# A change to a kernel

A Trainium2 kernel in raw Bass. Each change is traced through the code before it is run; then its result is given, and at the end why.

## The inputs

From the reference program:

~~~python
D_MODEL = 1024
BATCH = 1
SEQ = 512
DEPTH = 1
A_GROUPS = 4
A_GROUP_DIM = 128
A_WIDTH = A_GROUPS * A_GROUP_DIM
CHUNK = 128
N_HEADS = 4
HEAD_DIM = 128
B_WIDTH = N_HEADS * HEAD_DIM
KV_LATENT = 256
ROT_DIM = HEAD_DIM // 4
IDX_HEADS = 4
IDX_DIM = 64
IDX_ROT = IDX_DIM // 4
TOPK_MAX = 256
Q_BLOCK = 128
ROPE_THETA = 500000.0
N_BRANCHES = 2
PEER_HEADS = 8
PEER_KEY_DIM = 256
PEER_HALF = PEER_KEY_DIM // 2
N_KEYS = 128
N_EXPERTS = N_KEYS * N_KEYS
PEER_TOPK = 16
PEER_BLOCK = 128
EPS = 1e-6
SPLITS = (A_WIDTH, A_WIDTH, B_WIDTH, KV_LATENT, IDX_HEADS * IDX_DIM, IDX_DIM, IDX_HEADS, N_BRANCHES * D_MODEL)
IN_WIDTH = sum(SPLITS)
SPLIT_OFFSETS = tuple(int(o) for o in np.cumsum(SPLITS)[:-1])
D_MIX = D_MODEL
NEG = -1e30
FORCE = 1e6
F_FLOOR = 1e-30
NSA_HEADS = 8
NSA_KV_GROUPS = 2
NSA_HD = 64
CMP_LEN = 32
CMP_STRIDE = 16
CMP_HID = 256
SEL_BLOCK = 64
SEL_TOPK = 16
SEL_QBLOCK = 32
WINDOW = 512
WIN_QBLOCK = 128
HG_HEADS = 4
HG_DK = 128
HG_DV = 128
HG_CHUNK = 64
def setup_inputs(seed=0):
    out = dict(first_inputs(seed))
    for name, value in second_inputs(seed + 1).items():
        if name != "x":
            out[name + "_2"] = value
    return out
def setup_inputs(seed=0):
    import zlib
    import numpy as np
    out = dict(_drawn_inputs(seed))
    spreads = {}
    factors = {'norm1_g': 2.828,
     'v_norm_g': 7.087,
     'v_norm_b': 7.105,
     'kv_norm_g': 8.0,
     'q_norm_g': 8.0,
     'k_norm_g': 8.0,
     'norm2_g': 15.238,
     'ffn1_norm_2': 6.747,
     'mix_norm_2': 4.979,
     'cmp_pos_k_2': 200.0,
     'cmp_pos_v_2': 200.0,
     'hgrn_out_norm_2': 25.679,
     'ffn2_norm_2': 25.129,
     'final_norm_2': 21.615}
    for name, (base, spread) in spreads.items():
        noise = np.random.default_rng([zlib.crc32(name.encode()), seed]).standard_normal(out[name].shape)
        drawn = base * np.exp(spread * noise) if base else spread * noise
        out[name] = __import__('jax').numpy.asarray(drawn.astype(out[name].dtype))
    for name, factor in factors.items():
        out[name] = (out[name] * factor).astype(out[name].dtype)
    return out
~~~

## The kernel

This version passes the check below. Parts that the changes do not touch are left out, as marked.

~~~python
from contextlib import ExitStack
import concourse.bass as bass
from concourse import mybir
from concourse.alu_op_type import AluOpType as ALU
ACT = mybir.ActivationFunctionType
AX = mybir.AxisListType
F32 = mybir.dt.float32
F32R = mybir.dt.float32r
I32 = mybir.dt.int32
U32 = mybir.dt.uint32
P = 128
SEQ = 512
D = 1024
KC = D // P
# ... lines 15 to 17 left out
SPARSE = 128
DENSE = SEQ - SPARSE
TOKENS = DENSE // 8
class Chip:
    def __init__(self, nc, ctx):
        self.nc, self.ctx = nc, ctx
    def sb(self, name, shape, dt=F32):
        return self.ctx.enter_context(self.nc.sbuf_tensor(name, shape, dt, align_bytes=256 if dt == F32R else 32))
    def ps(self, name, shape, dt=F32):
        return self.ctx.enter_context(self.nc.psum_tensor(name, shape, dt))
    def sem(self, name):
        return self.ctx.enter_context(self.nc.semaphore(name))
def clear_semaphores(nc, sems, no_gpsimd_drain=False):
    with nc.Block(no_gpsimd_drain=no_gpsimd_drain) as block:
        @block.sync
        def _(sp):
            numbers = sorted(s.num for s in sems)
            begin = 0
            for i in range(1, len(numbers) + 1):
                if i == len(numbers) or numbers[i] != numbers[i - 1] + 1:
                    sp.sem_clear(range(numbers[begin], numbers[i - 1] + 1))
                    begin = i
def three_products(pe, out, w_high, w_low, x_high, x_low, first, last, skip=False):
# ... lines 41 to 46 left out
        self.raw = c.sb("first_raw", [P, PANEL])
        self.landed = c.sem("first_landed")
# ... lines 49 to 56 left out
        self.landed = [c.sem("gain_landed0"), c.sem("gain_landed1")]
# ... lines 58 to 65 left out
        self.hT, self.hi, self.lo, self.ahead = hT, hi, lo, ahead
        self.gain, self.gain_landed, self.gain_count = gain
        self.high, self.split = self.sems = [c.sem(f"{name}_plain_high"), c.sem(f"{name}_plain_split")]
# ... lines 69 to 79 left out
    def low_part(self, eng, kc):
        eng.wait_ge(self.high, kc + 1)
        eng.scalar_tensor_tensor(self.lo[:, kc, :], self.hT[:, kc, :], self.gain[:, kc:kc + 1],
                                 self.hi[:, kc, :].bitcast(F32), ALU.mult, ALU.subtract).then_inc(self.split, 1)
class FirstPanel:
    def __init__(self, c, name, first, hi, lo, high, split):
        self.first, self.turn, self.hi, self.lo, self.high, self.split = first, first.loads, hi, lo, high, split
# ... lines 87 to 91 left out
    def low_part(self, dve):
        dve.wait_ge(self.begun, 1)
        dve.tensor_tensor(self.lo[:, :PIECE], self.first.raw[:, :PIECE], self.hi[:, :PIECE].bitcast(F32), ALU.subtract
                          ).then_inc(self.begun_low, 1)
        dve.wait_ge(self.high, 1)
        dve.tensor_tensor(self.lo[:, PIECE:], self.first.raw[:, PIECE:], self.hi[:, PIECE:].bitcast(F32), ALU.subtract
                          ).then_inc(self.split, 1)
# ... lines 99 to 141 left out
    def tensor(self, pe):
        pe.wait_ge(self.ones_ready, 1)
        pe.wait_ge(self.sq_added, KC - 1)
        pe.matmul(self.sum_ps[:], self.ones[:], self.stat[:, 1, :], start=True, stop=True
                  ).then_inc(self.sum_ready, 1)
# ... lines 147 to 150 left out
def ffn_stage(nc, first, name, hT, plain, up_w, down_w, norm_g, then_load=None, final=None, spare=None, then_plain=None):
    R = 3
    x_hi, x_lo = plain.hi, plain.lo
    n_up, n_hid = up_w.shape[0], up_w.shape[0] // 2
    n_all = n_up + n_hid
    with ExitStack() as ctx:
        c = Chip(nc, ctx)
        raw = c.sb(f"{name}_raw", [P, R, PANEL])
# ... lines 159 to 167 left out
        banks = [c.ps(f"{name}_bank{f}", [P, SEQ]) for f in range(KC)]
        u_ps = [banks[4:6], banks[6:8]]
        norm = NormStage(c, name, hT, norm_g, banks[0], scaled[:, 0], prod, c.sb(f"{name}_stat", [P, 2, SEQ]))
        landed = [c.sem(f"{name}_landed{s}") for s in range(R)]
# ... lines 172 to 178 left out
        if final is not None:
# ... lines 180 to 185 left out
            squared, summed, mean, root, inverse, spread_done, normed, stored, const = final_sems = [
# ... lines 187 to 197 left out
        def low_part(dve, k):
            dve.wait_ge(high, k + 1)
            dve.tensor_tensor(lo[:, k % R, :], raw_of(k), hi[:, k % R, :].bitcast(F32), ALU.subtract
                              ).then_inc(split, 1)
# ... lines 202 to 375 left out
        self.raw, self.hi, self.lo = raw, hi, lo
class PanelStream:
# ... lines 378 to 389 left out
        self.landed = [c.sem(f"{name}_landed{s}") for s in range(RING)]
        self.stored = [c.sem(f"{name}_stored{s}") for s in range(2)]
        self.high, self.split, self.product, self.active = (
            c.sem(f"{name}_{x}") for x in ("high", "split", "product", "active"))
        self.sems = [*self.landed, *self.stored, self.high, self.split, self.product, self.active]
    def take_banks(self, c, name):
        self.ps = [c.ps(f"{name}_ps{s}", [P, SEQ]) for s in range(2)]
# ... lines 397 to 399 left out
    def load(self, sp, g, k, free=True):
# ... lines 401 to 416 left out
    def sync(self, sp):
        self.start_store(sp)
        groups = self.n // RING
        for k in range(RING):
            self.load(sp, 0, k)
        self.sync_groups(sp, 0, groups - 1)
        for k in range(RING):
            self.store(sp, groups - 1, k)
        self.wait_stored(sp, self.n)
# ... lines 426 to 438 left out
    def scalar(self, act, g, k, ends):
        if not ends or g * RING + k + 2 < self.n:
            self.high_part(act, g, k + 2)
        s = k % 2
        act.wait_ge(self.product, g * RING + (k + 1 + RING))
        act.wait_ge(self.stored[s], g * (RING // 2 * 16) + 16 * (k // 2 + 1))
        act.activation(self.out[:, s, :], self.ps[s][:], self.function).then_inc(self.active, 1)
    def low(self, eng, g, k):
# ... lines 447 to 450 left out
    def tensor(self, pe, g, k, part=slice(0, KC)):
        s = k % RING
        if part.start == 0:
            pe.wait_ge(self.split, g * RING + (k + 1 + RING))
            pe.wait_ge(self.active, g * RING + (k + 1))
        for kc in range(part.start, part.stop):
            cols = slice(kc * P, (kc + 1) * P)
            last = three_products(pe, self.ps[k % 2][:], self.hi[:, s, cols], self.lo[:, s, cols],
                                  self.x_hi[:, kc, :], self.x_lo[:, kc, :], kc == 0, kc == KC - 1)
        if part.stop == KC:
            last.then_inc(self.product, 1)
class Attention:
    def __init__(self, c, name, units, ident, banks=2):
        self.units, self.ident, self.banks = units, ident, banks
# ... lines 465 to 480 left out
    def vector(self, dve, beside=None):
        n = len(self.units)
        for i in range(n + 3):
            if i < n:
# ... lines 485 to 488 left out
                dve.tensor_tensor_reduce(out=self.biased[:, i % 2, :w], in0=self.s_ps[i % 2][:, :w], in1=u["bias"],
                                         scale=1.0, scalar=-3.0e38, op0=ALU.add, op1=ALU.max,
                                         accum_out=self.top[:, i:i + 1]).then_inc(self.maxed, 1)
                dve.wait_ge(self.maxed, i + 1)
                dve.tensor_scalar(self.shift[:, i:i + 1], self.top[:, i:i + 1], -u["scale"], None, ALU.mult
                                  ).then_inc(self.shifted, 1)
# ... lines 495 to 504 left out
                    dve.tensor_tensor(inverse, inverse, u["gate"], ALU.mult).then_inc(self.gated, 1)
# ... lines 506 to 514 left out
    def scalar(self, act, beside=None):
        n = len(self.units)
        for i in range(n + 1):
            if i < n:
                w = self.units[i]["width"]
                act.wait_ge(self.shifted, i + 1)
                if i >= 2:
                    act.wait_ge(self.turned, i - 1)
                act.activation(self.probs[:, i % 2, :w], self.biased[:, i % 2, :w], ACT.Exp, scale=self.units[i]["scale"],
                               bias=self.shift[:, i:i + 1], accum_out=self.total[:, i:i + 1]
                               ).then_inc(self.exped, 1)
            if i >= 1:
                j, w = i - 1, self.units[i - 1]["width"]
                act.wait_ge(self.turned, j + 1)
                if j >= 2:
                    act.wait_ge(self.weighted, j - 1)
                act.copy(self.probsT[:, j % 2, :w], self.t_ps[j % self.banks][:, :w]).then_inc(self.copied, 1)
            if beside is not None:
                beside(i)
    def tensor(self, pe, beside=None, between=None):
        n = len(self.units)
        for i in range(n + 2):
            if i < n:
                u = self.units[i]
                if i >= 2:
                    pe.wait_ge(self.maxed, i - 1)
                pe.matmul(self.s_ps[i % 2][:, :u["width"]], u["q"], u["k"], start=True, stop=True
                          ).then_inc(self.scored, 1)
            if between is not None:
                between(i)
            if 1 <= i <= n:
                j = i - 1
                pe.wait_ge(self.exped, j + 1)
                if j >= self.banks:
                    pe.wait_ge(self.copied, j - self.banks + 1)
                for b in range(self.units[j]["width"] // P):
                    cols = slice(b * P, (b + 1) * P)
                    last = pe.transpose(self.t_ps[j % self.banks][:, cols], self.probs[:, j % 2, cols], self.ident[:])
                last.then_inc(self.turned, 1)
            if beside is not None:
                beside(i)
            if i >= 2:
                j = i - 2
                u = self.units[j]
                pe.wait_ge(self.copied, j + 1)
                if j >= 2:
                    pe.wait_ge(self.stored, j - 1)
                blocks = u["width"] // P
                for b in range(blocks):
                    last = pe.matmul(self.o_ps[j % 2][:, :u["dv"]], self.probsT[:, j % 2, b * P:(b + 1) * P],
                                     u["v"](b), start=b == 0, stop=b == blocks - 1)
                last.then_inc(self.weighted, 1)
def norm_and_project(nc, first, name, hT, x_hi, x_lo, gain, w, dst, plain, then_load=None, x_landed=None, ring=None,
                     lent=None):
    n = w.shape[0]
    R, BANKS = RING, 6
    with ExitStack() as ctx:
# ... lines 572 to 574 left out
            tiles = [c.sb(f"{name}_{x}", [P, own, PANEL], dt) for x, dt in (("raw", F32), ("hi", F32R), ("lo", F32R))]
# ... lines 576 to 580 left out
        ps = [c.ps(f"{name}_ps{i}", [P, SEQ]) for i in range(BANKS)]
        norm = NormStage(c, name, hT, gain, c.ps(f"{name}_sum", [P, SEQ]), c.sb(f"{name}_sq", [P, 2, SEQ]),
                         c.sb(f"{name}_xn", [P, 2, SEQ]), c.sb(f"{name}_stat", [P, 2, SEQ]))
        landed = [c.sem(f"{name}_landed{s}") for s in range(R)]
        high, split, product, taken = named = [c.sem(f"{name}_{x}") for x in ("high", "split", "product", "taken")]
# ... lines 586 to 595 left out
        def low_part(dve, k):
            dve.wait_ge(high, k + 1)
            dve.tensor_tensor(lo[k % R], raw_of(k), hi[k % R].bitcast(F32), ALU.subtract
                              ).then_inc(split, 1)
# ... lines 600 to 692 left out
def project_onto(nc, first, name, x_hi, x_lo, w, hT, then_load, plain):
    n, R, BANKS = w.shape[0], RING, 4
    with ExitStack() as ctx:
        c = Chip(nc, ctx)
        raw = c.sb(f"{name}_raw", [P, R, PANEL])
        hi = c.sb(f"{name}_hi", [P, R, PANEL], F32R)
        lo = c.sb(f"{name}_lo", [P, R, PANEL], F32R)
        ps = [c.ps(f"{name}_ps{i}", [P, SEQ]) for i in range(BANKS)]
        landed = [c.sem(f"{name}_landed{s}") for s in range(R)]
        high, split, product, taken = named = [c.sem(f"{name}_{x}") for x in ("high", "split", "product", "taken")]
# ... lines 703 to 731 left out
                def low_part(k):
                    dve.wait_ge(high, k + 1)
                    dve.tensor_tensor(lo[:, k % R, :], raw_of(k), hi[:, k % R, :].bitcast(F32), ALU.subtract
                                      ).then_inc(split, 1)
# ... lines 736 to 761 left out
N_HEADS = 4
# ... lines 763 to 765 left out
TILES = SEQ // P
# ... lines 767 to 770 left out
U0, V0, Q0, C0, QI0, KI0, WI0 = 0, 4, 8, 12, 14, 16, 17
# ... lines 772 to 784 left out
        self.landed, self.positions = c.sem("m1_small"), c.sem("m1_positions")
# ... lines 786 to 798 left out
class Gates:
# ... lines 800 to 802 left out
        self.raw = c.sb("gs_raw", [P, 2, PANEL])
        self.hi = c.sb("gs_hi", [P, 2, PANEL], F32R)
        self.lo = c.sb("gs_lo", [P, 2, PANEL], F32R)
        self.landed = [c.sem(f"gs_landed{s}") for s in range(2)]
        self.high, self.split, self.product, self.evicted = named = [c.sem(f"gs_{x}") for x in (
            "high", "split", "product", "evicted")]
        self.sems = [*self.landed, *named]
# ... lines 810 to 826 left out
    def low(self, pool, k):
# ... lines 828 to 836 left out
        last = three_products(pe, ps[k % 2][:], self.hi[:, k % 2, cols], self.lo[:, k % 2, cols],
                              self.x_hi[:, kc, :], self.x_lo[:, kc, :], kc == 0, kc == KC - 1)
# ... lines 839 to 848 left out
def prepare_and_select(nc, smalls, gs, gs_stored, proj, kT, vv, wi, ident, select, ya_hi, ya_lo):
    with ExitStack() as ctx:
# ... lines 851 to 870 left out
        turned = c.sb("m1_turned", [P, SEQ])
        banks = [c.ps(f"m1_bank{i}", [P, SEQ]) for i in range(4)]
        gs_ps = [c.ps(f"gs_ps{i}", [P, SEQ]) for i in range(2)]
        job_banks = [c.ps(f"m1_job{i}", [P, SEQ]) for i in range(2)]
        S = {x: c.sem(f"m1_{x}") for x in (
            "const", "masked", "gelu", "vt", "ln_var", "ln_sd", "vnorm", "seq", "sq", "job", "took", "ms", "root", "rstd",
            "half", "angle", "sines", "normed", "off", "centred", "gated", "low", "z", "relu", "added", "causal", "scored", "copied")}
# ... lines 878 to 891 left out
        with nc.Block() as block:
# ... lines 893 to 938 left out
            def _(act):
# ... lines 940 to 992 left out
                act.copy(kT[:], bank("k")[:]).then_inc(S["copied"], 1)
# ... lines 994 to 996 left out
                act.wait_ge(job, NUM["vv"] + 1)
                act.copy(vv[:].rearrange("p t n -> p (t n)"), bank("vv")[:]).then_inc(S["copied"], 1)
# ... lines 999 to 1010 left out
            def _(dve):
# ... lines 1012 to 1039 left out
                def rope(x, tile, kind):
                    take(x)
                    then(dve.tensor_tensor(tile, tile, cos[kind][:], ALU.mult))
                    dve.tensor_tensor(turned[:], bank(x)[:], sin[kind][:], ALU.mult).then_inc(took, 1)
                    dve.wait_ge(took, TOOK[x])
                    then(dve.tensor_tensor(tile, tile, turned[:], ALU.add))
                def score(n):
# ... lines 1047 to 1052 left out
                    else:
                        dve.wait_ge(S["added"], n)
                        dve.scalar_tensor_tensor(select[:, t, :w], relu[:, n % 4, :w], wi[:, t, h:h + 1],
                                                 select[:, t, :w], ALU.mult, ALU.add).then_inc(S["added"], 1)
# ... lines 1057 to 1065 left out
                def value(t):
                    dve.wait_ge(S["centred"], t + 1)
                    then(dve.tensor_tensor(vn[:, t, :], vn[:, t, :], vg[:], ALU.mult))
                    dve.tensor_tensor(vn[:, t, :], vn[:, t, :], vb[:], ALU.add).then_inc(S["vnorm"], 1)
                def gated(g):
                    dve.wait_ge(S["z"], g + 1)
                    dve.tensor_tensor(proj[:, U0 + g, :], proj[:, U0 + g, :], banks[g][:], ALU.mult
                                      ).then_inc(S["gated"], 1)
# ... lines 1074 to 1082 left out
                dve.tensor_scalar(wi[:], bank("wi")[:].rearrange("p (t n) -> p t n", t=TILES)[:, :, 0:IDX_HEADS],
                                  float(IDX_HEADS) ** -0.5, None, ALU.mult).then_inc(took, 1)
# ... lines 1085 to 1089 left out
                dve.tensor_scalar(sd[:], mv[:, :, 1], EPS, None, ALU.add).then_inc(S["ln_var"], 1)
# ... lines 1091 to 1172 left out
            def _(pe):
# ... lines 1174 to 1212 left out
                def gating(g):
                    pe.matmul(banks[g][:], ones[0:1, :], bs[:, g, :].unsqueeze(1).broadcast_to([1, TILES, P]),
                              start=True, stop=False, skip_group_check=True)
                    for t in range(TILES):
                        last = pe.matmul(banks[g][:, t * P:(t + 1) * P], vn[:, t, g * P:(g + 1) * P], wsT[:, g, :],
# ... lines 1218 to 1225 left out
                for t in range(TILES):
                    for f in range(4):
                        last = pe.transpose(banks[t][:, f * P:(f + 1) * P], proj[:, V0 + f, t * P:(t + 1) * P],
# ... lines 1229 to 1243 left out
                pe.wait_ge(S["sq"], 2 + N_HEADS)
                sums(bank("sums")[:, :TILES], (0, 1))
                for h in range(N_HEADS):
# ... lines 1247 to 1267 left out
                start("vv")
                for t in range(TILES):
                    for k in range(2):
                        last = pe.matmul(bank("vv")[:, t * P:(t + 1) * P], proj[:, C0 + k, t * P:(t + 1) * P],
# ... lines 1272 to 1277 left out
                pe.wait_ge(S["sq"], 3 + N_HEADS)
                finish(sums(bank("sum_k"), (2 + N_HEADS,)))
                parts(2)
                pe.wait_ge(S["normed"], 2)
                turn("rot_q0", R128, proj[:, Q0, :])
# ... lines 1283 to 1286 left out
                pe.wait_ge(S["normed"], 2 + N_HEADS - 1)
                turn("rot_q1", R128, proj[:, Q0 + 1, :])
                parts(6)
                turn("rot_q2", R128, proj[:, Q0 + 2, :])
                parts(6)
                pe.wait_ge(S["normed"], 2 + N_HEADS)
                turn("rot_k", R128, kT[:])
                parts(6)
                turn("rot_q3", R128, proj[:, Q0 + 3, :])
                parts(5)
                pe.wait_ge(S["masked"], 1)
                pe.wait_ge(S["vnorm"], TILES)
                gating(0)
                parts(5)
                gating(1)
                parts(5)
                gating(2)
                parts(5)
# ... lines 1305 to 1356 stand in the diff
    with ExitStack() as ctx:
        c = Chip(nc, ctx)
        raw = c.sb("mg_raw", [P, R, PANEL])
        hi = c.sb("mg_hi", [P, R, PANEL], F32R)
        lo = c.sb("mg_lo", [P, R, PANEL], F32R)
        gate = c.sb("mg_gate", [P, G, 2, SEQ])
        m = c.sb("mg_m", [P, 2, SEQ])
        pa, pb = ([c.ps(f"mg_{x}{i}", [P, SEQ]) for i in range(2)] for x in ("pa", "pb"))
# ... lines 1365 to 1378 stand in the diff
            eng.wait_ge(S["high"], k + 1)
            eng.tensor_tensor(lo[:, k % R, :], raw_of(k), hi[:, k % R, :].bitcast(F32), ALU.subtract).then_inc(done, 1)
# ... lines 1381 to 1396 stand in the diff
                def high(k):
                    act.wait_ge(landed[k % R], 16 * (k // R + min(k % R, 1)))
                    if k >= R:
                        act.wait_ge(S["product"], k - R + 1)
                    act.copy(hi[:, k % R, :], raw_of(k)).then_inc(S["high"], 1)
                def gated(n):
                    act.wait_ge(gate_landed[n % G], 16 * (n // G + 1))
                    act.activation(gate[:, n % G], gate[:, n % G], ACT.Sigmoid).then_inc(S["gated"], 1)
                panel0.high_part(act)
                high(1)
                gated(0)
                for n in range(KC):
                    high(n + 2)
                    if n + 1 < KC:
                        gated(n + 1)
                    act.wait_ge(S["merged"], n + 1)
                    act.copy(m_hi[:, n, :], m[:, n % 2, :]).then_inc(S["m_high"], 1)
                plain.wait_gain(act)
                for f in range(KC):
                    if KC + f + 2 < n_all:
                        high(KC + f + 2)
                    if 1 <= f <= plain.ahead:
                        act.wait_ge(S["taken"], f)
# ... lines 1420 to 1430 stand in the diff
                    dve.wait_ge(S["gated"], n + 1)
                    dve.tensor_tensor(now[:, 0, :], now[:, 0, :], pa[n % 2][:], ALU.mult).then_inc(S["a"], 1)
                    dve.tensor_tensor(now[:, 1, :], now[:, 1, :], pb[n % 2][:], ALU.mult).then_inc(S["b"], 1)
                    dve.wait_ge(S["a"], n + 1)
                    dve.wait_ge(S["b"], n + 1)
                    if n >= 2:
                        dve.wait_ge(S["m_split"], n - 1)
                    dve.tensor_tensor(m[:, n % 2, :], now[:, 0, :], now[:, 1, :], ALU.add
                                      ).then_inc(S["merged"], 1)
                    dve.wait_ge(S["m_high"], n + 1)
                    dve.tensor_tensor(m_lo[:, n, :], m[:, n % 2, :], m_hi[:, n, :].bitcast(F32), ALU.subtract
                                      ).then_inc(S["m_split"], 1)
                plain.wait_gain(dve)
                for f in range(KC):
                    if POOL_LOWS <= KC + f + 2 < n_all:
                        low_part(dve, KC + f + 2, S["late_split"])
                    if f:
                        plain.low_part(dve, f - 1)
                    dve.wait_ge(S["product"], KC + f + 1)
                    dve.tensor_tensor(hT[:, f, :], hT[:, f, :], ps[f % BANKS][:], ALU.add).then_inc(S["taken"], 1)
            @block.tensor
            def _(pe):
                for n in range(KC):
                    if n >= 2:
                        pe.wait_ge(S["merged"], n - 1)
                    if n:
                        wait_low(pe, n)
                    for out, y_hi, y_lo, at in ((pa[n % 2], ya_hi, ya_lo, 0), (pb[n % 2], yb_hi, yb_lo, 4)):
                        for i in range(4):
                            if n == 0:
                                panel0.wait_low(pe, at + i)
                            cols = slice((at + i) * P, (at + i + 1) * P)
                            last = three_products(pe, out[:], hi[:, n % R, cols], lo[:, n % R, cols],
                                                  y_hi[:, i, :], y_lo[:, i, :], i == 0, i == 3)
                    last.then_inc(S["product"], 1)
                for f in range(KC):
# ... lines 1467 to 1470 left out
                    for kc in range(KC):
                        if f == 0:
                            pe.wait_ge(S["m_split"], kc + 1)
                        cols = slice(kc * P, (kc + 1) * P)
                        last = three_products(pe, ps[f % BANKS][:], hi[:, k % R, cols], lo[:, k % R, cols],
                                              m_hi[:, kc, :], m_lo[:, kc, :], kc == 0, kc == KC - 1)
                    last.then_inc(S["product"], 1)
    clear_semaphores(nc, [*landed, *gate_landed, *S.values(), *panel0.sems])
def first_mixer(nc, first, gains, x_landed, hT, x_hi, x_lo, s_hi, s_lo, d, then_plain):
    with ExitStack() as ctx:
        ya_hi, ya_lo, yb_hi, yb_lo = s_hi[:, :4, :], s_lo[:, :4, :], s_hi[:, 4:, :], s_lo[:, 4:, :]
        with ExitStack() as inner:
            c = Chip(nc, inner)
            proj = c.sb("m1_proj", [P, N_PROJ1, SEQ])
            plain = Plain(c, "p1", hT, gains.of("norm1_g"), s_hi, s_lo, 0)
            kT = c.sb("m1_kT", [P, SEQ])
            vv = c.sb("m1_vv", [P, TILES, P])
            wi = c.sb("m1_wi", [P, TILES, IDX_HEADS])
            ident = c.sb("m1_ident", [P, P])
            select = proj[:, V0:V0 + TILES, :]
            gs_out = c.sb("gs_out", [P, 2, SEQ])
            gs_stored = [c.sem(f"gs_stored{s}") for s in range(2)]
            with ExitStack() as preparing:
                gs = Gates(Chip(nc, preparing), first, d["w_gates"], x_hi, x_lo, gs_out, d["gates"])
                smalls = Smalls(Chip(nc, preparing))
# ... lines 1496 to 1501 left out
                prepare_and_select(nc, smalls, gs, gs_stored, proj, kT, vv, wi, ident, select, ya_hi, ya_lo)
                clear_semaphores(nc, gs.sems)
            def wait_gates_and_load(sp):
                for s in range(2):
                    sp.wait_ge(gs_stored[s], 16 * gs.n // 2)
                first.load(sp, d["w_merge"][0])
            attend_selected(nc, proj, kT, vv, select, ident, yb_hi, yb_lo, wait_gates_and_load)
            clear_semaphores(nc, gs_stored)
        m_hi, m_lo = (Chip(nc, ctx).sb(x, [P, KC, SEQ], F32R) for x in ("m_hi", "m_lo"))
        merge_and_project(nc, first, d["w_merge"], d["gates"], d["w_o"], hT,
                          lambda sp: first.load(sp, d["peer_wq"][0]), ya_hi, ya_lo, yb_hi, yb_lo, m_hi, m_lo, then_plain)
PEER_HEADS = 8
N_KEYS = 128
PEER_TOPK = 16
# ... lines 1516 to 1518 left out
def route_tokens(nc, stream, units, qT, keys, keys_landed, iota, packed, chosen, parted):
    with ExitStack() as ctx:
        c = Chip(nc, ctx)
        ident = c.sb("rt_ident", [P, P])
# ... lines 1523 to 1530 left out
        place = c.sb("rt_place", [P, PEER_HEADS, PEER_TOPK], U32)
# ... lines 1532 to 1539 left out
        banks = [c.ps(f"rt_bank{i}", [P, SEQ]) for i in range(4)]
# ... lines 1541 to 1543 left out
        EXPS_AT, TURN_AT = share // 4, share * 2 // 3
        S = {x: c.sem(f"rt_{x}") for x in ("const", "scored", "copied", "searched", "seq", "shifted",
                                           "exped", "resulted", "turned", "stored", "listed")}
        with nc.Block() as block:
# ... lines 1548 to 1566 left out
            def _(pe):
                pe.wait_ge(keys_landed, 16)
                pe.wait_ge(S["const"], 2)
                def turn(t):
                    pe.wait_ge(S["resulted"], t + 1)
                    if t >= 1:
                        pe.wait_ge(S["stored"], t)
# ... lines 1574 to 1576 left out
                    last.then_inc(S["turned"], 1)
# ... lines 1578 to 1626 left out
            def _(dve):
# ... lines 1628 to 1645 left out
                def keep(t):
                    dve.wait_ge(S["turned"], t + 1)
                    cols = slice(t * P, (t + 1) * P)
                    dve.tensor_copy(packed[:, :, cols], out_ps[:, :3 * P].rearrange("p (i t) -> p i t", i=3)
                                    ).then_inc(S["stored"], 1)
                def list_chosen():
                    dve.wait_ge(S["resulted"], 1)
                    row, col, gate = (result[:SPARSE, i].rearrange("p h k -> p (h k)") for i in range(3))
# ... lines 1654 to 1658 left out
                    dve.tensor_copy(listed[:, 2, :].bitcast(F32), gate).then_inc(S["listed"], 2)
# ... lines 1660 to 1696 left out
                dve.wait_ge(S["stored"], TILES)
    clear_semaphores(nc, [*S.values(), keys_landed])
def build_routing(nc, stream, done, iota, packed, routing, load_ahead):
# ... lines 1700 to 1706 left out
    with ExitStack() as ctx:
# ... lines 1708 to 1712 left out
        banks = [c.ps(f"br_bank{i}", [P, 4, N_KEYS]) for i in range(4)]
        stream.take_banks(c, "bs")
        S = {x: c.sem(f"br_{x}") for x in ("picked", "hots", "product", "taken", "stored0", "stored1")}
        stored = [S["stored0"], S["stored1"]]
        with nc.Block() as block:
# ... lines 1718 to 1729 left out
            def _(dve):
                dve.sem_inc(S["picked"], 2)
                dve.sem_inc(S["hots"], 2)
                def body(it, o, step, n, k):
# ... lines 1734 to 1737 left out
                    dve.wait_ge(S["product"], n + 1)
# ... lines 1739 to 1751 left out
                pe.sem_inc(S["product"], 2)
# ... lines 1753 to 1793 left out
        self.unit = c.sb("cb_unit", [P, RING, DENSE])
# ... lines 1795 to 1798 left out
        self.sems = [*self.b_landed, *self.h_landed, *self.r_landed]
def combine_experts(nc, stream, ahead, hT, hidden, routing, chosen, parted, table, gathered, down_w, then_load, then_plain):
# ... lines 1801 to 1803 left out
    with ExitStack() as ctx:
# ... lines 1805 to 1808 left out
        unit, route = ahead.unit, ahead.route
# ... lines 1810 to 1826 left out
        with nc.Block(no_gpsimd_drain=True) as block:
# ... lines 1828 to 2017 left out
NSA_HEADS = 8
NSA_GROUPS = 2
NSA_HD = 64
CMP_LEN = 32
CMP_STRIDE = 16
# ... lines 2023 to 2028 left out
HQ, HF, HI, HG = 0, 4, 8, 12
# ... lines 2030 to 2036 left out
def project_and_compress(nc, first, gain, hT, plain, d, proj, hg, f, qp, rstd, vsel, vwin, gates, o_tok, ident, far):
    scale = float(NSA_HD) ** -0.5
    NB = CMP_BLOCKS
    BOTH = NSA_GROUPS * NB
    R = 3
# ... lines 2042 to 2048 left out
    TURN_AT = {6: (0, 1), 7: (2, 3)}
# ... lines 2050 to 2052 left out
    with ExitStack() as ctx:
        c = Chip(nc, ctx)
        raw = c.sb("p_raw", [P, R, PANEL])
        hi = c.sb("p_hi", [P, R, PANEL], F32R)
        lo = c.sb("p_lo", [P, R, PANEL], F32R)
# ... lines 2058 to 2079 left out
        S = {x: c.sem(f"cp_{x}") for x in (
            "high", "split", "product", "taken",
            "w", "hturned", "hidden", "const", "scaling", "biases", "turned", "copied", "gates", "gated", "blocks",
            "part_used", "hid", "gelu", "kc", "kcopied", "scored", "seq", "shifted", "exped", "weights", "pturned", "pcopied",
            "out", "stored", "lb", "lb_shift", "lb_exp", "sig", "nsig", "silu", "f", "key", "query")}
        landed = [c.sem(f"p_landed{i}") for i in range(R)]
        panel0 = FirstPanel(c, "p2", first, hi[:, 0, :], lo[:, 0, :], S["high"], S["split"])
        parts_landed = [c.sem(f"cp_part_landed{i}") for i in range(N_PARTS)]
        z, q, gate = (hg[:, x:x + 4, :] for x in (HF, HQ, HG))
# ... lines 2089 to 2101 left out
        with nc.Block() as block:
# ... lines 2103 to 2313 left out
            def _(dve):
# ... lines 2315 to 2319 left out
                def low_part(k):
                    dve.wait_ge(S["high"], k + 1)
                    dve.tensor_tensor(lo[:, k % R, :], raw_of(k), hi[:, k % R, :].bitcast(F32), ALU.subtract
                                      ).then_inc(S["split"], 1)
# ... lines 2324 to 2331 left out
                def fill_blocks(kv):
                    dve.wait_ge(S["taken"], kv + 1)
                    tile = (KCMP, VCMP)[kv]
                    for a in range(2):
                        tokens = proj[:, tile, CMP_STRIDE * a:CMP_STRIDE * (a + NB)]
                        place = pos[:, kv, CMP_STRIDE * a:CMP_STRIDE * (a + 1)]
# ... lines 2338 to 2346 left out
                def shift(t):
# ... lines 2348 to 2351 left out
                    for g in range(NSA_GROUPS):
                        heads = slice(4 * g, 4 * g + 4)
# ... lines 2354 to 2368 left out
                    dve.tensor_copy(o_tok[:, t, :], o_ps[:]).then_inc(S["stored"], 1)
# ... lines 2370 to 2454 left out
def attend_and_recur(nc, att, c, w_hg, then_load, proj, hg, f, qp, rstd, ident, out_norm, o_tok, x_hi, x_lo):
    HT = HG_HEADS * TILES // 2
    n_units = len(att.units)
    R, N_LAST = 2, len(HG_LAST)
    FROM = 4
    raw = c.sb("hp_raw", [P, R, PANEL])
    hi = c.sb("hp_hi", [P, R, PANEL], F32R)
    lo = c.sb("hp_lo", [P, R, PANEL], F32R)
    panel_ps = c.ps("hp_ps", [P, SEQ])
    landed = [c.sem(f"hp_landed{i}") for i in range(R)]
    kr, q, inp, gate = (hg[:, x:x + 4, :] for x in (HF, HQ, HI, HG))
# ... lines 2466 to 2476 left out
    ps = [c.ps(f"hg_ps{i}", [P, SEQ]) for i in range(2)]
    S = {x: c.sem(f"hg_{x}") for x in (
        "high", "split", "product", "taken", "gate", "gain", "zeros", "masks", "v_turned", "v_copied", "paired", "same", "scored", "doubled", "keys_doubled", "masked",
        "k_turned", "k_copied", "added", "state", "whole", "squared", "mean", "root", "inverse", "normed",
        "y_turned", "y", "y_high", "y_low", "o_turned", "o_high", "o_low")}
# ... lines 2482 to 2504 left out
    with nc.Block() as block:
# ... lines 2506 to 2538 left out
            def low_part(k):
                pool.wait_ge(S["high"], k + 1)
                pool.tensor_tensor(lo[:, k % R, :], raw[:, k % R, :], hi[:, k % R, :].bitcast(F32), ALU.subtract
                                   ).then_inc(S["split"], 1)
# ... lines 2543 to 2550 left out
        def _(pe):
# ... lines 2552 to 2658 left out
            def beside(i):
                if 0 <= i - V_AT < TILES:
                    turn_values(i - V_AT)
                if 0 <= i - SAME_AT < 4:
                    same_token(i - SAME_AT)
                if level_of(i):
                    level(*level_of(i))
                if i in K_AT:
                    turn_keys(K_AT.index(i))
                if i in WRITE_AT:
                    write(WRITE_AT.index(i))
                if i in TILE_AT:
                    whole_tile(TILE_AT.index(i))
                if 0 <= i - Y_AT < TILES:
                    turn_result(i - Y_AT)
                if i in O_AT:
                    turn_attended(O_AT.index(i))
# ... lines 2676 to 2678 left out
        def _(act):
# ... lines 2680 to 2695 left out
            def beside(i):
                if i in cast_at:
                    high_part(cast_at.index(i))
                if 0 <= i - 1 - V_AT < TILES:
                    t = i - 1 - V_AT
                    act.wait_ge(S["v_turned"], t + 1)
                    act.copy(v_tok[:, t, :], ps[t % 2][:]).then_inc(S["v_copied"], 1)
                if i - 1 in K_AT:
                    t = K_AT.index(i - 1)
                    act.wait_ge(S["k_turned"], t + 1)
                    act.copy(k_tok[t], ps[BANK_OF_K[t]][:]).then_inc(S["k_copied"], 1)
                if i - 1 in TILE_AT:
                    square(TILE_AT.index(i - 1))
                if i == MEAN_AT:
                    act.wait_ge(S["taken"], N_LAST)
                    act.activation(flat(gate), flat(gate), ACT.Silu).then_inc(S["gate"], 1)
                    act.wait_ge(S["mean"], 1)
                    act.activation(root[:], root[:], ACT.Sqrt).then_inc(S["root"], 1)
                if 0 <= i - 2 - Y_AT < TILES:
                    t = i - 2 - Y_AT
                    at = slice(t * P, (t + 1) * P)
                    act.wait_ge(S["y"], t + 1)
                    act.copy(y_hi[:, :, at], y[:, :, at]).then_inc(S["y_high"], 1)
                if i - 1 in O_AT:
                    high_attended(O_AT.index(i - 1))
# ... lines 2721 to 2743 left out
            def place(m, e):
                size = 1 << m
                shape = [P, HT, P // 2 // size, size]
                dve.wait_ge(S["masks"], 2 * m + 3)
                if m:
                    dve.wait_ge(S["masked"], 2 * (m - 1) + e + 1)
                else:
                    dve.wait_ge(S["same"], 2 * e + 2)
                to = pairs[:, e * HT:(e + 1) * HT, :].rearrange("p a (b two i) -> p a b two i", two=2, i=size)
                mask = masks[:, m].bitcast(U32).rearrange("p (b i) -> p b i", i=size).unsqueeze(1)
                dve.copy_predicated(to[:, :, :, 1, :], mask.broadcast_to(shape),
                                    ps[e][:].rearrange("p (a b i) -> p a b i", a=HT, i=size)).then_inc(S["masked"], 1)
# ... lines 2756 to 2789 left out
            def beside(i):
                if 0 <= i - 1 - SAME_AT < 4:
                    if i - 1 == SAME_AT:
                        dve.wait_ge(S["zeros"], 1)
                    place_same(i - 1 - SAME_AT)
                if level_of(i - 1):
                    double(*level_of(i - 1))
                    place(*level_of(i - 1))
                if i in last_of:
                    take(last_of.index(i))
                if i - 1 in WRITE_AT:
                    step(WRITE_AT.index(i - 1))
                if i == MEAN_AT:
                    dve.wait_ge(S["squared"], TILES)
                    dve.tensor_scalar(root[:], squares[:], 1.0 / P, EPS, ALU.mult, ALU.add).then_inc(S["mean"], 1)
                if i == MEAN_AT + 1:
                    dve.wait_ge(S["root"], 1)
                    dve.reciprocal(inverse[:], root[:]).then_inc(S["inverse"], 1)
                    dve.wait_ge(S["inverse"], 1)
                    dve.wait_ge(S["gain"], 16)
                    dve.wait_ge(S["gate"], 1)
                if 0 <= i - MEAN_AT - 2 < TILES:
                    norm(i - MEAN_AT - 2)
                if 0 <= i - 1 - Y_AT < TILES:
                    gated(i - 1 - Y_AT)
                if 0 <= i - 3 - Y_AT < TILES:
                    low_result(i - 3 - Y_AT)
                if i - 2 in O_AT:
                    low_attended(O_AT.index(i - 2))
# ... lines 2819 to 2835 left out
        def unit(t, h, branch):
            part = slice(h // 4 * NSA_HD, (h // 4 + 1) * NSA_HD)
            w, at = (t + 1) * P, (TILES - 1 - t) * P
            keys, values = ((KSEL, vsel), (KWIN, vwin))[branch - 1]
            return dict(q=proj[part, NQ0 + h % 4, t * P:(t + 1) * P], k=proj[part, keys, :w], width=w,
                        bias=far[:, at:at + w], v=lambda b: values[:, b, part], dv=NSA_HD, add=True,
                        gate=gates[:, t, 3 * h + branch:3 * h + branch + 1], scale=float(NSA_HD) ** -0.5 * slope_of(h),
                        out=o_tok[:, t, h * NSA_HD:(h + 1) * NSA_HD])
# ... lines 2844 to 2904 left out
def laid_out(inputs):
    import numpy as np
    I = {k: np.asarray(v) for k, v in inputs.items()}
# ... lines 2908 to 2966 left out
~~~

## The check

Each version is built for the chip and then run in the instruction-level simulator with its race detector on. The run must end, and the outputs must be finite and agree with the reference within bounds. A version can fail by a data race, a semaphore race, a deadlock, NaN or inf, wrong values, a read of memory that it has not written, or a refusal by the build. The simulator fills memory that was never written with NaN and refuses most reads of bytes that still belong to an earlier tile. The race detector takes semaphore waits and drains, with what follows from them, as order. Queue order serves between TensorE's matmuls and transposes, except in the row-tile case below; on another engine it does not order a compute instruction's write after an earlier compute instruction's read, whatever the distance. It also counts as data races, when nothing orders them, two engines on one PSUM bank and 32-partition quadrant, reads included; two matmuls from different row tiles of one tiling mode into one bank and quadrant; and two Pool instructions in which different Q7 cores both read or both write the same 16 partitions, the cores being counted from each operand's start partition. A wait on an engine's compute instruction covers its earlier compute instructions. Most reads of SBUF or PSUM bytes last written under another tensor's name are refused, padding included.

## Change 1, to the kernel above

~~~diff
--- before.py
+++ after.py
@@ -1305,52 +1305,71 @@
                 gating(3)
                 parts(gs.n * KC - at[0])
     clear_semaphores(nc, [*S.values(), smalls.landed, smalls.positions])
-def turn_to_features(nc, name, tok, n, hi, lo, ident):
+def attend_selected(nc, proj, kT, vv, select, ident, yb_hi, yb_lo, then_load):
     with ExitStack() as ctx:
         c = Chip(nc, ctx)
-        banks = [c.ps(f"{name}_bank{i}", [P, SEQ]) for i in range(4)]
-        turned, high, low = (c.sem(f"{name}_{x}") for x in ("turned", "high", "low"))
+        yb = c.sb("yb", [P, TILES, N_HEADS * P])
+        def unit(t, h):
+            w = (t + 1) * P
+            return dict(q=proj[:, Q0 + h, t * P:(t + 1) * P], k=kT[:, :w], width=w, bias=select[:, t, :w],
+                        v=lambda b: vv[:, b, :], dv=P, gate=None, add=False, scale=float(P) ** -0.5,
+                        out=yb[:, t, h * P:(h + 1) * P])
+        att = Attention(c, "att1", [unit(t, h) for t in range(TILES) for h in range(N_HEADS)],
+                        ident)
+        banks = [c.ps(f"yb_turn{i}", [P, SEQ]) for i in range(2)]
+        turned, high, low = named = [c.sem(f"yb_{x}") for x in ("turned", "high", "low")]
+        TURN_AT = {N_HEADS * t + 7: t for t in range(TILES - 1)}
+        LAST = TILES - 1
+        def place(x, t, heads=slice(0, N_HEADS)):
+            return x[:, heads, t * P:(t + 1) * P]
+        def of_bank(t, heads=slice(0, N_HEADS)):
+            return banks[t % 2][:].rearrange("p (h s) -> p h s", s=P)[:, heads]
         with nc.Block() as block:
+            block.sync(then_load)
             @block.tensor
             def _(pe):
-                for f in range(n):
-                    if f >= 4:
-                        pe.wait_ge(low, f - 3)
-                    for t in range(TILES):
-                        last = pe.transpose(banks[f % 4][:, t * P:(t + 1) * P], tok[:, t, f * P:(f + 1) * P],
-                                            ident[:])
-                    last.then_inc(turned, 1)
+                def beside(i):
+                    if i in TURN_AT:
+                        t = TURN_AT[i]
+                        pe.wait_ge(att.stored, N_HEADS * (t + 1))
+                        if t >= 2:
+                            pe.wait_ge(low, t - 1)
+                        for h in range(N_HEADS):
+                            last = pe.transpose(banks[t % 2][:, h * P:(h + 1) * P], yb[:, t, h * P:(h + 1) * P], ident[:])
+                        last.then_inc(turned, 1)
+                att.tensor(pe, beside)
+                pe.wait_ge(low, LAST - 1)
+                for h in range(N_HEADS):
+                    pe.wait_ge(att.stored, N_HEADS * LAST + h + 1)
+                    pe.transpose(banks[LAST % 2][:, h * P:(h + 1) * P], yb[:, LAST, h * P:(h + 1) * P], ident[:]
+                                 ).then_inc(turned, 1)
             @block.scalar
             def _(act):
-                for f in range(n):
-                    act.wait_ge(turned, f + 1)
-                    act.copy(hi[:, f, :], banks[f % 4][:]).then_inc(high, 1)
+                def beside(i):
+                    if i - 1 in TURN_AT:
+                        t = TURN_AT[i - 1]
+                        act.wait_ge(turned, t + 1)
+                        act.copy(place(yb_hi, t), of_bank(t)).then_inc(high, 1)
+                att.scalar(act, beside)
+                for h in range(N_HEADS):
+                    one = slice(h, h + 1)
+                    act.wait_ge(turned, LAST + h + 1)
+                    act.copy(place(yb_hi, LAST, one), of_bank(LAST, one)).then_inc(high, 1)
             @block.vector
             def _(dve):
-                for f in range(n):
-                    dve.wait_ge(high, f + 1)
-                    dve.tensor_tensor(lo[:, f, :], banks[f % 4][:], hi[:, f, :].bitcast(F32), ALU.subtract
-                                      ).then_inc(low, 1)
-    clear_semaphores(nc, [turned, high, low])
-def attend_selected(nc, proj, kT, vv, select, ident, yb_hi, yb_lo, then_load):
-    with ExitStack() as outer:
-        yb = Chip(nc, outer).sb("yb", [P, TILES, N_HEADS * P])
-        with ExitStack() as ctx:
-            c = Chip(nc, ctx)
-            def unit(t, h):
-                w = (t + 1) * P
-                return dict(q=proj[:, Q0 + h, t * P:(t + 1) * P], k=kT[:, :w], width=w, bias=select[:, t, :w],
-                            v=lambda b: vv[:, b, :], dv=P, gate=None, add=False, scale=float(P) ** -0.5,
-                            out=yb[:, t, h * P:(h + 1) * P])
-            att = Attention(c, "att1", [unit(t, h) for t in range(TILES) for h in range(N_HEADS)],
-                            ident)
-            with nc.Block() as block:
-                block.sync(then_load)
-                block.scalar(att.scalar)
-                block.vector(att.vector)
-                block.tensor(att.tensor)
-            clear_semaphores(nc, att.sems)
-        turn_to_features(nc, "yb_turn", yb, N_HEADS, yb_hi, yb_lo, ident)
+                def beside(i):
+                    if i - 2 in TURN_AT:
+                        t = TURN_AT[i - 2]
+                        dve.wait_ge(high, t + 1)
+                        dve.tensor_tensor(place(yb_lo, t), of_bank(t), place(yb_hi, t).bitcast(F32), ALU.subtract
+                                          ).then_inc(low, 1)
+                att.vector(dve, beside)
+                for h in range(N_HEADS):
+                    one = slice(h, h + 1)
+                    dve.wait_ge(high, LAST + h + 1)
+                    dve.tensor_tensor(place(yb_lo, LAST, one), of_bank(LAST, one), place(yb_hi, LAST, one).bitcast(F32),
+                                      ALU.subtract).then_inc(low, 1)
+        clear_semaphores(nc, [*att.sems, *named])
 def merge_and_project(nc, first, w_merge, gates, w_o, hT, then_load, ya_hi, ya_lo, yb_hi, yb_lo, m_hi, m_lo, plain):
     n_all, R, G, BANKS = 2 * KC, RING, 3, 4
     POOL_LOWS = KC + 2
@@ -1365,14 +1384,16 @@
         ps = [c.ps(f"wo_ps{i}", [P, SEQ]) for i in range(BANKS)]
         landed = [c.sem(f"mg_landed{i}") for i in range(R)]
         gate_landed = [c.sem(f"mg_gate_landed{i}") for i in range(G)]
-        S = {x: c.sem(f"mg_{x}") for x in ("high", "split0", "pool_split", "late_split", "product", "gated", "a", "b",
+        S = {x: c.sem(f"mg_{x}") for x in ("high", "split0", "early_split", "pool_split", "late_split", "product", "gated", "a", "b",
                                            "merged", "m_high", "m_split", "taken")}
         panel0 = FirstPanel(c, "mg", first, hi[:, 0, :], lo[:, 0, :], S["high"], S["split0"])
         def raw_of(k):
             return raw[:, k % R, :] if k else first.raw[:]
         def wait_low(eng, k):
-            if k < POOL_LOWS:
-                eng.wait_ge(S["pool_split"], k)
+            if k == 1:
+                eng.wait_ge(S["early_split"], 1)
+            elif k < POOL_LOWS:
+                eng.wait_ge(S["pool_split"], k - 1)
             else:
                 eng.wait_ge(S["late_split"], k - POOL_LOWS + 1)
         def low_part(eng, k, done):
@@ -1381,16 +1402,17 @@
         with nc.Block() as block:
             @block.sync
             def _(sp):
-                for k in range(n_all):
+                def load_gates(n):
+                    if n >= G:
+                        sp.wait_ge(S["merged"], n - G + 1)
+                    sp.dma_start(gate[:, n % G], gates[2 * n:2 * n + 2].rearrange("n p s -> p n s")
+                                 ).then_inc(gate_landed[n % G], 16)
+                for k in range(1, n_all):
                     if k > R:
                         wait_low(sp, k - R)
-                    if k:
-                        sp.dma_start(raw[:, k % R, :], w_merge[k] if k < KC else w_o[k - KC]).then_inc(landed[k % R], 16)
-                    if k < KC:
-                        if k >= G:
-                            sp.wait_ge(S["merged"], k - G + 1)
-                        sp.dma_start(gate[:, k % G], gates[2 * k:2 * k + 2].rearrange("n p s -> p n s")
-                                     ).then_inc(gate_landed[k % G], 16)
+                    sp.dma_start(raw[:, k % R, :], w_merge[k] if k < KC else w_o[k - KC]).then_inc(landed[k % R], 16)
+                    if k <= KC:
+                        load_gates(k - 1)
                 then_load(sp)
             @block.scalar
             def _(act):
@@ -1420,11 +1442,12 @@
                         plain.high_part(act, f - 1)
             @block.gpsimd
             def _(pool):
-                for k in range(1, POOL_LOWS):
+                for k in range(2, POOL_LOWS):
                     low_part(pool, k, S["pool_split"])
             @block.vector
             def _(dve):
                 panel0.low_part(dve)
+                low_part(dve, 1, S["early_split"])
                 for n in range(KC):
                     now = gate[:, n % G]
                     dve.wait_ge(S["product"], n + 1)
~~~

### Trace

1. Hunks in order.
 - `turn_to_features` goes away, with its four banks and its `turned`, `high`, `low` semaphores.
 - `attend_selected` now holds `yb`, the `Attention` object, two banks `yb_turn0/1` and new `turned`, `high`, `low`. The turning of `yb` into `yb_hi`/`yb_lo` moves into `beside` callbacks at `TURN_AT`, plus a per-head tail for tile `LAST` = 3.
 - `merge_and_project` gains the semaphore `early_split`, and `wait_low` is renumbered.
 - Its sync loop starts at k = 1 and loads gate k-1 after panel k.
 - The Pool loop starts at 2, and Vector takes panel 1's low part.

2. PSUM count. `Attention` indexes `s_ps[i % 2]`, `t_ps[j % self.banks]` with `banks=2`, and `o_ps[j % 2]`, which is six banks. Two `[P, SEQ]` fp32 tiles of 2 KiB each make eight, the number per partition. The Trainium skill's PSUM page gives eight banks, so the count is exactly full. SBUF `yb` has its former size. Its lifetime now coincides with the rest of the attention tiles, as it already did.

3. `TURN_AT`: `N_HEADS * t + 7` for t = 0, 1, 2 gives {7: 0, 11: 1, 15: 2}, with n = 16 units. TensorE's loop runs i = 0..17, Scalar's 0..16, Vector's 0..18. Scalar acts at 8, 12, 16 and Vector at 9, 13, 17. All are in range. The tail of `Attention.vector`, where `stored` is incremented and `beside` called, is left out.

4. Is there a deadlock at TensorE i = 7? It waits `att.stored >= 4`. Unit 3's `weighted` is issued at i = 5, since j = i - 2. Vector's loop of n + 3 trips points to a store of unit j at about trip j + 3, so unit 3 at trip 6, which needs scores already issued by TensorE at i = 6. Scalar at i = 8 waits `turned >= 1`, from TensorE i = 7. Vector at trip 9 waits `high >= 1`, from Scalar i = 8. At i = 15, TensorE waits `stored >= 12` and `low >= 1`, the latter given at Vector's trip 9. No cycle shows in the printed lines.

5. Bank reuse for tiles 0 to 2. Tile 0 uses bank 0, tile 1 bank 1, tile 2 bank 0 again. Tile 2's transposes follow `pe.wait_ge(low, t - 1)` = 1, so Vector's read of tile 0 is over, and that read followed `high >= 1`, after Scalar's. In one tile, all four transposes come before one `turned` increment, then Scalar, then Vector. The chain TensorE, Scalar, Vector is serial on each bank, closed by `dve.wait_ge(high, t + 1)`.

6. The tail, tile 3, bank `LAST % 2` = 1. The entry wait is `pe.wait_ge(low, LAST - 1)` = 2, meaning tiles 0 and 1 are subtracted, so bank 1's earlier readers are finished. Counts: `turned` is 3 on entry; head h raises it to 4 + h, and Scalar waits `LAST + h + 1` = 4 + h. `high` matches the same way. The numbers close with no missed increment.

7. Does anything separate the engines within bank 1 in the tail? TensorE head h waits only for `att.stored >= 13 + h`, then writes columns h*128..h*128+127 of bank 1 on all 128 partitions. Scalar head 0 runs `act.copy(place(yb_hi, LAST, one), of_bank(LAST, one))` after `turned >= 4`, reading columns 0..127 of the same bank and all four quadrants.
 TensorE head 1's transpose waits `stored >= 14`. That increment comes from Vector's `att.vector`, whose `beside` waits on `high` reach only 3 (t = 2). The copy that raises `high` to 4 is therefore not before `stored` 14, nor before 15 or 16. Conversely Scalar's head 0 copy waits for `turned` 4, which is before head 1's transpose. So that read and that write have no order in either direction.

8. Could disjoint columns excuse it? The skill's PSUM page says the hazard goes by bank and 32-partition quadrant, not by address, and that two engines there at once raise a collision, disjoint columns included. The check counts it too. The suspicion stands.

9. The same tail has a second pair. Vector head 0 waits `high >= 4` and reads `of_bank(LAST, one)` columns 0..127; Scalar head 1 waits `turned >= 5` and reads columns 128..255 of bank 1. Neither waits on the other: Scalar's tail never waits on `low`. Read against read of two engines in one bank counts as well. TensorE heads 1 to 3 likewise have no wait on `low` beyond 2, though heads up to 3 are ordered before Vector's subtractions only by their own `turned`; Vector head 0 against TensorE head 3 is ordered through `stored` 16 on Vector's queue at most from the other side, so it stays weaker evidence than step 7.

10. The removed function's order: it put four transposes of feature f before one `turned`, with `dve.wait_ge(high, f + 1)` after Scalar, and bank f to itself. Splitting one bank among four independent handshakes is what lost that whole-bank separation.

11. Operands: `place` gives [128, 4, 128], matching `of_bank`; Scalar writes fp32r `yb_hi`, and Vector's subtraction has one PSUM input, `yb_hi` being SBUF. Legal. `clear_semaphores` covers `att.sems` and `named`.

12. `merge_and_project` counts. Pool does k = 2..9, so `pool_split` reaches 8; `wait_low(k)` for k = 2 asks 1 and for k = 9 asks 8. k = 1 asks `early_split >= 1`, raised by Vector's `low_part(dve, 1, ...)`. That waits `high >= 2`, from `panel0.high_part` and `high(1)`, neither waiting on Vector's merge loop. Late ones are unaltered. `early_split` is in `S`, hence cleared.

13. Sync loop: gates n = 0..7 at k = 1..8. At k = 4, n = 3 waits `merged >= 1`; that needs panel 0, `high(2)` and gates 0 and 1, all loaded at k <= 2. At k = 8, n = 7 waits `merged >= 5`, whose needs reach Scalar's `high(6)` and gate 5, loaded at k = 6. Slot `gate[:, n % G]` is reused after `merged`, so after its last reader. Panel slot 1 is reloaded behind `early_split`. This half closes.

14. Ranking: the only fault found is the bank 1 conflict in the tail, between TensorE's transpose of head h + 1 and Scalar's copy of head h, and between Scalar and Vector reads. It is missing order rather than a matter of data, and it comes before any value check. The forecast is a data race reported on `yb_turn1`.

Verdict before the run: it fails with a data race (chance of passing: 4 in 100).

### Result

The version failed with a data race.

~~~text
PsumBankConflict: PSUM bank conflict (core 0): Activation READ(yb_turn1) and the earlier PE WRITE(yb_turn1) both use PSUM bank 7, partitions 0-31, and nothing orders them: the earlier instruction is PE instruction #1049 and engine Activation is only synchronized with PE instructions through #1048.
Prior Instruction I-2423 :  PE Matmult wait:S[att1_stored]>=14 out=[dt.float32@yb_turn1_set+128:[[512, 128], [1, 128]]] in=[dt.float32@m1_ident_set:[[128, 128], [1, 128]], dt.float32@yb_set+1664:[[2048, 128], [1, 128]]] start_tensor_calc=True stop_tensor_calc=True is_transpose=True tile_size=(128, 128) tile_position=(0, 0)  update:S[yb_turned]++1
Current Instruction I-2529 : ACT TensorCopy wait:S[yb_turned]>=4 out=[dt.float32r@s_hi_set+2432:[[4096, 128], [1, 128]]] in=[dt.float32@yb_turn1_set:[[512, 128], [1, 128]]]  update:S[yb_high]++1
~~~

## Trying a fix

Step 7 found it: PE #1049, waiting `att1_stored` 14, is head 1's transpose at `yb_turn1+128`; the ACT copy at `yb_turned` 4 is head 0's. Step 9's ACT/DVE reads share the slip. Heads must alternate banks, each reuse waiting on `low`, which cures both and keeps the overlap.

~~~diff
--- before.py
+++ after.py
@@ -1339,8 +1339,8 @@
                         last.then_inc(turned, 1)
                 att.tensor(pe, beside)
-                pe.wait_ge(low, LAST - 1)
                 for h in range(N_HEADS):
+                    pe.wait_ge(low, LAST + h - 1)
                     pe.wait_ge(att.stored, N_HEADS * LAST + h + 1)
-                    pe.transpose(banks[LAST % 2][:, h * P:(h + 1) * P], yb[:, LAST, h * P:(h + 1) * P], ident[:]
+                    pe.transpose(banks[(LAST + h) % 2][:, h * P:(h + 1) * P], yb[:, LAST, h * P:(h + 1) * P], ident[:]
                                  ).then_inc(turned, 1)
             @block.scalar
@@ -1355,5 +1355,5 @@
                     one = slice(h, h + 1)
                     act.wait_ge(turned, LAST + h + 1)
-                    act.copy(place(yb_hi, LAST, one), of_bank(LAST, one)).then_inc(high, 1)
+                    act.copy(place(yb_hi, LAST, one), of_bank(LAST + h, one)).then_inc(high, 1)
             @block.vector
             def _(dve):
@@ -1368,5 +1368,5 @@
                     one = slice(h, h + 1)
                     dve.wait_ge(high, LAST + h + 1)
-                    dve.tensor_tensor(place(yb_lo, LAST, one), of_bank(LAST, one), place(yb_hi, LAST, one).bitcast(F32),
+                    dve.tensor_tensor(place(yb_lo, LAST, one), of_bank(LAST + h, one), place(yb_hi, LAST, one).bitcast(F32),
                                       ALU.subtract).then_inc(low, 1)
         clear_semaphores(nc, [*att.sems, *named])
~~~

Heads 0 and 2 use bank 1, heads 1 and 3 bank 0. The waits on `low` for 2, 3, 4, 5 cover the previous subtraction on each bank, so PE, ACT and DVE take each bank in turn. Head 2's wait needs only head 0's chain, and head 3's only head 1's, so no cycle arises. No bank or semaphore is added. The remaining risk is a hidden fault in left-out lines of `Attention` or in `merge_and_project`, which the first failure stopped short of testing. Chance of passing: 88 in 100.

The patched version passed the check.

The pass confirms that the bank conflict is gone and that no second fault shows in the simulator; the patched version was not run on a chip. The patch cures the fault. It gives up overlap between heads h and h + 2 and keeps it between neighbours. "Heads must alternate banks" is too strong: a single handshake over the tile would order the bank too. "Head 2's wait needs only head 0's chain, and head 3's only head 1's" is false: `low` is one count, so 4 also needs the three tiles' subtractions and 5 also head 0's.

## Why change 1 failed

The rule comes from the message and the Trainium skill's PSUM page: two engines on one bank and 32-partition quadrant need an order, whatever the columns. Before the change each feature had its own bank, with four transposes before one `turned`, then Scalar's `high`, then Vector's `low`.

A chip could be harmed: the page reports `PSUM_COLLISION`, status 1004, and mostly wrong data for a colliding reader when the accesses overlap. Whether they overlap in this kernel was not run.

The trace in hindsight. The forecast was right. Step 7 decided it, naming the pair that the message names, and step 8 supplied the bank rule.

Step 9 is false in "Vector head 0 against TensorE head 3 is ordered through `stored` 16 on Vector's queue at most from the other side". Vector's subtraction waits only `high` >= 4, which follows head 0's transpose; `stored` 16 precedes both Vector's subtraction and TensorE's head 3 transpose and orders neither against the other. That pair is unordered too, as is the Scalar and Vector read pair; the message names neither.

Step 2 is false in "as it already did": before the change `yb` stood in an outer `ExitStack` and outlived the attention tiles, until `turn_to_features` had read it.

Step 4 rested on the left-out end of `Attention.vector`. That the patched version passed settles its deadlock doubt in the simulator, and bears out step 13's conclusion about the merge as well.

Step 13 overstates what `merged` needs. `merged` 1 follows `gated(0)`, which Scalar issues before `high(2)` and `gated(1)`, and `merged` 5 follows `gated(4)`, issued before `high(6)` and `gated(5)`. The true needs are loaded earlier still, so its conclusion stands.

To carry over. When a handshake over one PSUM bank is split into column pieces, check each piece's reads against the writes of every later piece, and against other engines' reads, by bank and quadrant rather than by column.
